# A change to a kernel

A Trainium2 kernel in raw Bass. Each change is traced through the code before it is run; then its result is given, and at the end why.

## The inputs

From the reference program:

~~~python
D_MODEL = 1024
BATCH = 1
SEQ = 512
DEPTH = 2
MIX_WIDTH = D_MODEL
MLA_WIDTH = D_MODEL // 2
SGU_WIDTH = D_MODEL // 4
POOL_WIDTH = D_MODEL // 4
MLA_HEADS = 4
V_HEAD = MLA_WIDTH // MLA_HEADS
QK_NOPE = 64
QK_ROPE = 32
QK_HEAD = QK_NOPE + QK_ROPE
Q_LORA = D_MODEL // 4
KV_LORA = D_MODEL // 8
ROPE_THETA = 10000.0
Q_BLOCK = 128
SGU_HEADS = 4
SGU_HEAD_DIM = SGU_WIDTH // SGU_HEADS
CHUNK = 128
POOL_WINDOWS = (2, 4, 8, 16)
POOL_GROUPS = len(POOL_WINDOWS)
POOL_GROUP_DIM = POOL_WIDTH // POOL_GROUPS
IN_WIDTH = Q_LORA + KV_LORA + QK_ROPE + 2 * SGU_WIDTH + POOL_WIDTH
FFN_HIDDEN = -(-8 * D_MODEL // (3 * 256)) * 256
EPS = 1e-6
HG_HEADS = 4
HG_HEAD_DIM = 128
HG_DIM = HG_HEADS * HG_HEAD_DIM
GLA_HEADS = 4
GLA_DK = 64
GLA_DV = 128
GLA_KDIM = GLA_HEADS * GLA_DK
GLA_VDIM = GLA_HEADS * GLA_DV
GLA_RANK = 16
GLA_TAU = 16.0
LA_CHUNK = 64
NSA_HEADS = 8
NSA_KV_GROUPS = 2
NSA_REP = NSA_HEADS // NSA_KV_GROUPS
NSA_DH = 64
NSA_DIM = NSA_HEADS * NSA_DH
SLC_BLK = 64
def setup_inputs(seed=0):
    out = dict(first_inputs(seed))
    for name, value in second_inputs(seed + 1).items():
        if name != "x":
            out[name + "_2"] = value
    return out
def setup_inputs(seed=0):
    import zlib
    import numpy as np
    out = dict(_drawn_inputs(seed))
    spreads = {}
    factors = {'g_mix_norm': 3.57,
     'g_q_lat': 8.0,
     'g_kv_lat': 4.229,
     'g_q_head': 7.56,
     'g_k_head': 8.0,
     'g_sgu_v': 26.944,
     'b_spatial': 8.0,
     'g_out_mla': 6.026,
     'g_out_sgu': 8.0,
     'g_out_pool': 8.0,
     'g_ffn_norm': 6.457,
     'norm1_g_2': 4.216,
     'hg_lb_2': 8.0,
     'hg_norm_g_2': 44.994,
     'gla_b_2': 4.319,
     'gla_norm_g_2': 43.733,
     'cmp_pos_k_2': 157.688,
     'cmp_pos_v_2': 123.098,
     'cmp_w1_k_2': 10.016,
     'cmp_w2_k_2': 9.751,
     'norm2_g_2': 19.251,
     'final_norm_g_2': 25.788,
     'cmp_w1_v_2': 2.724}
    for name, (base, spread) in spreads.items():
        noise = np.random.default_rng([zlib.crc32(name.encode()), seed]).standard_normal(out[name].shape)
        drawn = base * np.exp(spread * noise) if base else spread * noise
        out[name] = __import__('jax').numpy.asarray(drawn.astype(out[name].dtype))
    for name, factor in factors.items():
        out[name] = (out[name] * factor).astype(out[name].dtype)
    return out
~~~

## The kernel

This version passes the check below. Parts that the changes do not touch are left out, as marked.

~~~python
import math
from contextlib import ExitStack
import numpy as np
import concourse.bass as bass
from concourse import mybir
F32 = mybir.dt.float32
F32R = mybir.dt.float32r
I32 = mybir.dt.int32
U32 = mybir.dt.uint32
ACT = mybir.ActivationFunctionType
ALU = mybir.AluOpType
AX_X = mybir.AxisListType.X
# ... lines 13 to 16 left out
ND = D // P
LAYERS = 2
EPS = 1e-6
NEG = -1e30
TILE = 1024
RING = 3
# ... lines 23 to 25 left out
FFN_TILES = 3 * FB
PER1 = MIX1_TILES + FFN_TILES
PER2 = MIX2_TILES + FFN_TILES
BASE2 = LAYERS * PER1
ALL_TILES = LAYERS * (PER1 + PER2)
# ... lines 31 to 50 left out
class Signal:
    def __init__(self, sem, per, start=0):
        self.sem, self.per, self.start = sem, per, start
    def __call__(self, n, k):
        return self.sem, n * self.per + (self.start + k)
def build(nc, xT, pos, wstream, params, const, outT):
    ctx = ExitStack()
    with ctx:
        def sb(name, shape, dt=F32):
            return ctx.enter_context(nc.sbuf_tensor(name, shape, dt))
        def signal(name, per, start=0):
            return Signal(ctx.enter_context(nc.semaphore(name)), per, start)
        x = sb("x", [P, ND, T])
        ring = sb("ring", [P, RING, TILE])
# ... lines 65 to 73 left out
        ARENA = MIX + ND * T + 4 * TILE
# ... lines 75 to 82 left out
        w_hi = sb("w_hi", [P, 2, TILE], F32R)
        w_lo = sb("w_lo", [P, 2, TILE], F32R)
# ... lines 85 to 103 left out
        W0 = 18848
        prob = view(W0, 2, 1280)
        probT = view(W0 + 2560, 2, 1280)
        ST = [view(W0 + 2048 * i, 4, T) for i in range(2)]
        PS0 = [0, P, 3 * P, 6 * P]
        PT0 = [0, 4 * P, 7 * P, 9 * P]
        sq = view(W0 + 5120, 2, T)
        m1, m1_at = {}, {}
        at = 0
        for name, dims in [("qlat", (2, T)), ("kvlat", (T,)), ("krope", (T,)), ("u", (2, T)), ("v", (NT, 256)),
                           ("pin", (2, T + 16)), ("win_a", (T + 16,)), ("win_b", (T + 16,)), ("qh", (4, T)),
                           ("kh", (4, T)), ("V", (NT, T)), ("mix", (ND, T)), ("win_m", (2, T))]:
            m1[name] = view(at, *dims)
            m1_at[name] = at
            at += int(np.prod(dims))
        assert at <= W0, at
        m1["cos"], m1["sin"] = rope1[:, 0, :], rope1[:, 1, :]
        at = W0
        for name, dims in [("sqlat", (3, T)), ("ta", (T,)), ("tb", (T,)), ("sqkr", (T,))]:
            m1[name] = view(at, *dims)
            m1_at[name] = at
            at += int(np.prod(dims))
        m2 = {}
        at = 0
        for name, dims in [("hq", (4, T)), ("hk", (4, T)), ("hlf", (4, T)), ("hv", (NT, T)), ("hy", (4, T)),
                           ("gq", (2, T)), ("gk", (2, T)), ("glf", (2, T)), ("gv", (NT, T)), ("gy", (4, T)),
                           ("nv", (NT, 256)), ("gate", (NT, 24)), ("hid", (124,)), ("kc", (62,)), ("vc", (128,)),
                           ]:
            m2[name] = view(at, *dims)
            at += int(np.prod(dims))
        assert at <= W0, at
        at = 0
        for name, dims in [("nq", (4, T)), ("ck", (2, T)), ("cv", (2, T)), ("ks", (2, T)), ("kw", (2, T))]:
            m2[name] = view(at, *dims)
            at += int(np.prod(dims))
        nprob = [[view(W0 + 2560 * i + 1280 * e, 1280) for e in range(2)] for i in range(2)]
        nprobT = [view(W0 + 5120, 1280), view(6144, 1280)]
        cm = [view(W0 + 5120 + 256 * i, 2, NT * NCMP) for i in range(2)]
        cm_max, cm_sum, cm_rec = (view(W0 + 6144 + 8 * i, 2, NT) for i in range(3))
        m2["X"] = rope1[:, 0, :]
        m2["Eq"], m2["Ek"] = rope1[:, 1, 0:256], rope1[:, 1, 256:T]
        ropec, ropes = rope2[:, 0, :], rope2[:, 1, :]
        ksl = rope2
        qsl = view(W0 + 4096, 2, T)
        m2["cmpT"] = view(10240, 8, T)
        m2["m"] = view(10240, ND, T)
        m2["sig"] = view(W0, 6, T)
        sgt = view(m1_at["ta"], NT, 256)
        h_tmp = [act_hi[:, j, :] for j in range(ND)]
        mix_hi = [act_hi[:, 12 + j, :] for j in range(ND)]
        m_hi = [act_hi[:, 8 + j, :] for j in range(ND)]
        wo_lo = [act_hi[:, j, :] for j in range(ND)]
        nsq = view(FB * T, ND, T)
# ... lines 157 to 162 stand in the diff
        s_pos = ctx.enter_context(nc.semaphore("positions_loaded"))
        s_par = signal("params_loaded", 16)
        s_rope = ctx.enter_context(nc.semaphore("rope_angles"))
        s_ropea = ctx.enter_context(nc.semaphore("rope_sines"))
        s_out = ctx.enter_context(nc.semaphore("output_stored"))
        x_ready = signal("residual_block_ready", ND)
        n_sq = signal("norm_squares", ND)
        n_ac = signal("norm_squares_added", ND - 2)
        n_ss = signal("norm_sum", 1)
        n_sd = signal("norm_std", 1)
        n_rc = signal("norm_rstd", 1)
        n_rs = signal("norm_rstd_spread", 1)
        n_rp = signal("norm_rstd_copied", 1)
        h_ready = signal("h_block_ready", ND, 1)
        gu_mm = signal("gate_up_product", 2 * FB)
        silu = signal("gate_silu", FB)
        act_ready = signal("ffn_hidden_ready", FB, 3)
        down_mm = signal("down_tile_done", FB - 2)
        down_out = signal("down_block_done", ND)
        gate_s = signal("gate_scaled", FB, 3)
        act_v = signal("ffn_hidden_value", FB)
        act_w = signal("ffn_hidden_scaled", FB)
        act_h = signal("ffn_hidden_high", FB)
        h_h = signal("ffn_input_high", ND)
        w_h = signal("weight_tile_high", FFN_TILES + 1)
        w_split = signal("weight_tile_split", FFN_TILES, RING)
        w_first = signal("last_tile_first_half_split", 1)
        w1_h = signal("mixer1_tile_high", ND)
        w1_split = signal("mixer1_tile_split", ND)
        w2_h = signal("mixer2_tile_high", ZS + 24 + ND)
        w2_split = signal("mixer2_tile_split", ZS + 24 + ND)
        hh_t = signal("h_high_made", ND)
        hh_l = signal("h_low_ready", ND)
        hh_r = signal("h_high_ready", ND)
        wo_h = signal("w_out_input_high", ND)
        wo_r = signal("w_out_input_ready", ND)
        z_mm = signal("z1_product", 22)
        z_out = signal("z1_copied", 22)
        z_sq = signal("z1_squares", 3)
        lat_ss = signal("latent_sum", 2)
        lat_sd = signal("latent_std", 2)
        lat_rc = signal("latent_rstd", 2)
        lat_rs = signal("latent_rstd_spread", 2)
        lat_n = signal("latent_normed", 3)
        hd_sq = signal("head_squares", 9)
        hd_ss = signal("head_sum", 8)
        hd_sd = signal("head_std", 8)
        hd_rc = signal("head_rstd", 8)
        hd_rs = signal("head_rstd_spread", 8)
        hd_n = signal("head_normed", 8)
        hd_rot = signal("head_rotated", 8)
        hd_t = signal("head_rope_parts", 16)
        hd_r = signal("head_roped", 8)
        sg_q = signal("sgu_squares", 1)
        sg_ss = signal("sgu_sumsq", 1)
        sg_sd = signal("sgu_std", 1)
        sg_rs = signal("sgu_rstd", 1)
        sg_w = signal("sgu_weights_masked", 4)
        sg_v = signal("sgu_values_normed", NT)
        sg_mm = signal("sgu_mixed", 2)
        sg_z = signal("sgu_biased", 2)
        sg_g = signal("sgu_gated", 2)
        pw = signal("pool_step", 13)
        pl_m = signal("pool_means", 2)
        pl_mm = signal("pool_product", 2)
        pl_o = signal("pool_out", 2)
        mx_sq = signal("mix_squares", ND)
        mx_ss = signal("mix_sum", 3)
        mx_sd = signal("mix_std", 3)
        mx_rc = signal("mix_rstd", 3)
        mx_rs = signal("mix_rstd_spread", 3)
        mx_n = signal("mix_normed", ND)
        wo_mm = signal("w_out_product", ND)
        def attention_signals(tag, units):
            return {k: signal(f"{tag}_{k}", n * units) for k, n in
                    [("scores", 4), ("maxed", 4), ("exped", 4), ("recip", 1), ("gated", 1), ("scaled", 4),
                     ("turned", 4), ("turned_out", 4), ("pv", 1)]}
        at1 = attention_signals("mla", HEADS1)
        ns_z = signal("nsa_mask_laid", 2)
        ns_s = signal("nsa_pair_scores", 32)
        ns_m = signal("nsa_pair_masked", 32)
        ns_e = signal("nsa_pair_exped", 32)
        ns_w = signal("nsa_pair_weights_step", 16)
        ns_c = signal("nsa_pair_scaled", 8)
        ns_t = signal("nsa_block_turned", 64)
        ns_o = signal("nsa_block_copied", 64)
# ... lines 249 to 321 left out
        def halves(a, m, which):
            return a.rearrange("p (g two m) -> p g two m", two=2, m=m)[:, :, which, :]
# ... lines 324 to 334 left out
        Y = {}
# ... lines 336 to 339 left out
        for name, n, tile in order:
            for i in range(n):
                Y[name, i] = (len(Y), tile)
        YKEYS = list(Y)
# ... lines 344 to 351 left out
        def tile_in(l, base, per, t):
            return slot[t % RING], l * (16 * per // RING) + 16 * ((base + t) // RING + 1)
        FREE1 = [(z_mm, k) for k in (1, 2, 3, 4, 5, 6, 7, 8, 9, 10, 14, 22)] + \
                [(w1_split, j + 1) for j in range(ND)] + ["pad"]
        FREE2 = [(y_mm, k) for k in (*range(1, 11), 12)] + [(w2_split, k + 1) for k in range(ZS)] + \
                [(ch_mm, 1), (ch_mm, 2), (ch_mm, 3), (ch_mm, 4)]
        for i in range(4):
            FREE2 += [(w2_split, ZS + 6 * i + k) for k in range(1, 7)] + \
                     [(br_mm, 6 * i + k) for k in (2, 4, 6)]
        FREE2 += [(w2_split, ZS + 24 + j + 1) for j in range(ND)]
        assert len(FREE1) == MIX1_TILES and len(FREE2) == MIX2_TILES, (len(FREE1), len(FREE2))
        @block.sync
        def _(sp):
            def load(t, r):
                sp.dma_start(ring[:, r, :],
                             wstream[bass.ds(t, 1)].rearrange("a p n -> p (a n)")).then_inc(slot[r], 16)
            def layer(l, nf, base, per, free):
# ... lines 369 to 371 left out
                def wait_product(t):
                    if t < 0:
                        sp.wait_ge(*w_split(nf, t + 1))
                    elif t < mix:
                        if free[t] == "pad":
                            sp.wait_ge(*tile_in(l, base, per, t))
# ... lines 378 to 382 left out
                for t in range(mix + 2 * RING):
                    wait_product(t - RING)
                    load(l * per + (base + t), t % RING)
                with sp.Fori(1, 11) as it:
                    for r in range(6):
                        sp.wait_ge(w_split.sem, nf * FFN_TILES + it * 6 + (w_split.start + r - RING + 1))
                        load(l * per + it * 6 + (base + mix + r), r % RING)
# ... lines 390 to 396 left out
            with sp.Fori(0, LAYERS) as l:
                layer(l, l + LAYERS, BASE2, PER2, FREE2)
# ... lines 399 to 404 left out
        def _(pe):
# ... lines 406 to 424 left out
            def wide(out, r, rhs, n=ND, cols=P, coming=None):
                for k in range(n):
                    if coming is not None:
                        pe.wait_ge(*h_ready(coming, k + 1))
                    last = product(out, ring[:, r, k * P:k * P + cols], rhs[:, k, :], k == 0, k == n - 1)
                return last
            def token_major(out, r, first=0, cols=P, coming=None):
                for m in range(NT):
                    for k in range(ND):
                        if coming is not None and m == 0:
                            pe.wait_ge(*h_ready(coming, k + 1))
                        last = product(out[:, m * cols:(m + 1) * cols], h[:, k, m * P:m * P + P],
                                       ring[:, r, k * P + first:k * P + first + cols], k == 0, k == ND - 1)
                return last
            def halves_product(out, w, k, hi, lo, start, stop):
                ks = slice(k * P, k * P + P)
                product(out, w_hi[:, w, ks], hi, start, False)
                product(out, w_hi[:, w, ks], lo, False, False)
                return product(out, w_lo[:, w, ks], hi, False, stop)
            def w_out(nf, l, split, hi, lo, order):
                for j in range(ND):
                    pe.wait_ge(*split(l, j + 1))
# ... lines 447 to 451 left out
            def ffn(nf, norm_pass):
                def gate_up(g, r, it):
                    for w, (banks, used) in enumerate(((bank[0:3], gate_s), (bank[3:6], act_ready))):
                        pe.wait_ge(w_split.sem, nf * FFN_TILES + it * 6 + (w_split.start + 2 * g + w + 1))
                        pe.wait_ge(used.sem, nf * FB + it * RING + (used.start + g - 2))
# ... lines 457 to 540 left out
            def mixer1(l):
                def z_wait(g, tile=None):
                    if tile is not None:
                        pe.wait_ge(*tile_in(l, 0, PER1, tile))
# ... lines 545 to 553 left out
                for g in range(4):
                    z_wait(g, g)
                    wide(bank[g % 3][:, :], g % RING, h, coming=2 * l if g == 0 else None).then_inc(z_mm.sem, 1)
                for c in range(2):
                    z_wait(4 + c, 4 + c)
                    token_major(bank[(4 + c) % 3], (4 + c) % RING).then_inc(z_mm.sem, 1)
# ... lines 560 to 562 left out
                for g in range(6, 10):
                    z_wait(g, g)
                    wide(bank[g % 3][:, :], g % RING, h).then_inc(z_mm.sem, 1)
                    if g == 6:
                        lat_spread(1)
                def head(i):
# ... lines 569 to 571 left out
                    if i < 4:
                        pe.wait_ge(*lat_n(l, 2))
                        for c in range(2):
                            at = c * 384 + i * QK1
                            last = product(b[0:QK1, :], ring[:, 10 % RING, at:at + QK1], m1["qlat"][:, c, :],
                                           c == 0, c == 1)
                    else:
                        pe.wait_ge(*lat_n(l, 3))
                        at = (i - 4) * NOPE1
                        last = product(b[0:NOPE1, :], ring[:, 11 % RING, at:at + NOPE1], m1["kvlat"])
# ... lines 582 to 600 left out
                def value(m):
                    z_wait(18 + m)
                    product(bank[(18 + m) % 3][:, :], m1["kvlat"][:, m * P:m * P + P],
                            ring[:, 11 % RING, 256:768]).then_inc(z_mm.sem, 1)
# ... lines 605 to 659 left out
            def mixer2(l):
                def project(key, part=None):
                    name, i = key
                    g, tile = Y[key]
# ... lines 664 to 666 left out
                    if name == "gdec":
                        pe.wait_ge(*y_out(l, Y["glr", 0][0] + 1))
                        last = product(b[:, :], par[0:16, PAR2["w_gla"]][:, i * P:i * P + P], ropec[0:16, :])
                    elif name == "glr":
                        pe.wait_ge(*tile_in(l, BASE2, PER2, tile))
                        last = wide(b[0:16, :], tile % RING, h, cols=16)
                    elif name == "ngate":
                        last = token_major(b, tile % RING, 16, 24)
                    elif name in ("hi", "gv", "nv"):
                        pe.wait_ge(*tile_in(l, BASE2, PER2, tile + i))
                        last = token_major(b, (tile + i) % RING, coming=4 + 2 * l if g == 0 else None)
                    else:
                        s = tile + i - 11
                        if part != 1:
                            pe.wait_ge(*w2_split(l, s + 1))
# ... lines 682 to 693 left out
                for u, q, k, lf, heads in LIN:
# ... lines 695 to 698 left out
                    for v in range(10):
                        for head, lo, hi in heads:
                            rows = slice(lo, hi)
                            if v == 0:
                                pe.wait_ge(*(y_out(l, Y["hq", u][0] + 1) if u < 4 else
                                             y_out(l, Y["gq", u - 4][0] + 1)))
# ... lines 705 to 740 left out
                def hidden(n):
                    data, done, posn, b1, b2 = ((m2["cv"], cv_o(l, 3), "pos_v", 6, 3),
                                                (m2["ck"], rp_o(l, 4), "pos_k", 4, 5))[n // 2]
                    if n % 2 == 0:
                        pe.wait_ge(*done)
                    t = 39 + n
                    pe.wait_ge(*tile_in(l, BASE2, PER2, t))
                    for p in range(8 * (n % 2), 8 * (n % 2) + 8):
                        w = ring[:, t % RING, (p % 8) * P:(p % 8) * P + P]
# ... lines 750 to 848 left out
                def merge(it):
                    for r in range(6):
                        if isinstance(it, int) and r == 1:
                            pe.wait_ge(*no_y(l, 4))
                        pe.wait_ge(w2_split.sem, l * w2_split.per + it * 6 + (ZS + r + 1))
                        pe.wait_ge(mg_s.sem, l * 24 + it * 6 + (mg_s.start + r - 2))
                        for k in range(ND):
                            last = halves_product(bank[(r + 2) % 3][:, :], r % 2, k, h_hi[:, k, :], h_lo[:, k, :],
                                                  k == 0, k == ND - 1)
                        last.then_inc(mg_mm.sem, 1)
                        if isinstance(it, int) and r < 4:
                            lin_spread(2 * r)
                            lin_spread(2 * r + 1)
                    if isinstance(it, int):
                        pe.wait_ge(*lo_n(l, 8))
                    for r in range(6):
                        sem, v = tile_in(l, BASE2, PER2, 49 + r // 2)
                        pe.wait_ge(sem, v + it * 48)
                        pe.wait_ge(br_m.sem, l * 24 + it * 6 + (br_m.start + r - 2))
                        y = (m2["hy"], m2["gy"], m2["nq"])[r % 3]
                        for c in range(4):
                            at = (r % 2) * 512 + c * P
                            last = product(bank[3 + r % 3][:, :], ring[:, (49 + r // 2) % RING, at:at + P],
                                           y[:, c, :], c == 0, c == 3)
                        last.then_inc(br_mm.sem, 1)
                merge(0)
                with pe.Fori(1, 4) as it:
                    merge(it)
                w_out(l + LAYERS, l, lambda l, k: w2_split(l, ZS + 24 + k), m_hi, wo_lo, range(ND))
            def lin_pv(l, head):
                pe.wait_ge(*ln_st(l, LIN_PLACED[head]))
                if head > 0:
                    pe.wait_ge(*lo_o(l, head))
                else:
                    pe.wait_ge(*y_out(l, Y["hi", 3][0] + 1))
                if head >= 4:
                    pe.wait_ge(*y_out(l, Y["gv", 3][0] + 1))
                for st in range(NT):
                    last = product(bank[7][:, st * P:T], lin_value(head, st), ST[head % 2][:, st, st * P:T],
                                   st == 0, st == NT - 1)
                last.then_inc(ln_pv.sem, 1)
            def lin_sum(l, head):
                pe.wait_ge(*lo_y(l, head + 1))
                token_sums(bank[7], [(sq[:, head % 2, :], ALL)]).then_inc(lo_ss.sem, 1)
            pe.wait_ge(s_const, 16)
            with pe.Fori(0, LAYERS) as l:
                norm(2 * l)
                mixer1(l)
                ffn(l, 2 * l + 1)
            with pe.Fori(0, LAYERS) as l:
                norm(2 * l + 4)
                mixer2(l)
                ffn(l + LAYERS, 2 * l + 5)
            norm(8)
        @block.gpsimd
# ... lines 904 to 911 stand in the diff
            def mixer1(l):
                for s in range(ND):
                    po.wait_ge(*tile_in(l, 0, PER1, 12 + s))
                    if s < 2:
                        po.wait_ge(*h_ready(2 * l, 1))
                    else:
                        po.wait_ge(*wo_mm(l, s - 1))
                    halves(ring[:, (12 + s) % RING, :], s % 2, w1_h, l * ND + (s + 1), w1_split)
            def mixer2(l):
                def split(s, it=0):
                    if s < ZS:
                        t, dt = 11 + s, 6
                    elif s < ZS + 24:
                        t, dt = 43 + 9 * ((s - ZS) // 6) + (s - ZS) % 6, 9
                    else:
                        t, dt = 79 + s - ZS - 24, 0
                    sem, v = tile_in(l, BASE2, PER2, t)
                    po.wait_ge(sem, v + it * (16 * dt // RING))
                    if s < 2:
                        po.wait_ge(*h_ready(4 + 2 * l, 1))
                    elif s < 6:
                        po.wait_ge(*y_mm(l, WHOLE + s - 1))
                    elif s < ZS + 2:
                        po.wait_ge(y_mm.sem, l * y_mm.per + it * 6 + (WHOLE + s + 1))
                    elif s < ZS + 26:
# ... lines 937 to 950 stand in the diff
                    for s in range(ZS + 2, ZS + 8):
                        split(s, it)
                for s in range(ZS + 20, ZS + 24 + ND):
                    split(s)
            def ffn(l, nf, base, mix, per):
                def split(s, it=0):
                    raw, w = ring[:, (mix + s) % RING, :], s % 2
                    sem, v = tile_in(l, base, per, mix + s)
                    po.wait_ge(sem, v + it * 32)
                    if s < 2:
                        po.wait_ge(*wo_mm(nf, ND - 1 + s))
                    elif s < 2 * FB + 2:
                        po.wait_ge(gu_mm.sem, nf * gu_mm.per + it * 6 + (s - 1))
                    else:
                        po.wait_ge(down_mm.sem, nf * down_mm.per + it * 6 + (s - 2 * FB - 1))
                    if s < FFN_TILES - 1:
                        halves(raw, w, w_h, nf * w_h.per + it * 6 + (s + 1), w_split)
                    else:
                        for n, done in enumerate((w_first, w_split)):
                            c = slice(n * TILE // 2, (n + 1) * TILE // 2)
                            times_one(w_hi[:, w, c], raw[:, c], TILE // 2).then_inc(w_h.sem, 1)
                            po.wait_ge(*w_h(nf, FFN_TILES + n))
                            po.tensor_tensor(w_lo[:, w, c], raw[:, c], w_hi[:, w, c].bitcast(F32), ALU.subtract)\
                                .then_inc(done.sem, 1)
                for s in range(2):
                    split(s)
                with po.Fori(0, 7) as it:
                    for s in range(2, 8):
                        split(s, it)
                for s in range(44, 46):
                    split(s)
                with po.Fori(0, 3) as it:
                    for s in range(46, 52):
                        split(s, it)
                for s in range(64, 66):
                    split(s)
            po.wait_ge(s_const, 16)
            po.sem_inc(w_split.sem, w_split.start)
            with po.Fori(0, LAYERS) as l:
                mixer1(l)
                ffn(l, l, 0, MIX1_TILES, PER1)
            with po.Fori(0, LAYERS) as l:
                mixer2(l)
                ffn(l, l + LAYERS, BASE2, MIX2_TILES, PER2)
        @block.scalar
        def _(sc):
            def eps(rows, name="eps"):
                return C(name, rows)
            def std(out, b, scale, done, eps_name="eps"):
                sc.activation(out, b[:, 0:NT], ACT.Sqrt, bias=eps(ALL, eps_name), scale=scale).then_inc(done.sem, 1)
            ALL = slice(0, P)
            def norm(n):
                for j in range(ND):
# ... lines 1004 to 1007 left out
            def ffn(n, nf, gains):
                for j in range(ND):
                    sc.wait_ge(*x_ready(n, j + 1))
                    sc.activation(h_hi[:, j, :], x[:, j, :], ACT.Copy, scale=gains[:, j:j + 1]).then_inc(h_h.sem, 1)
# ... lines 1012 to 1015 left out
                sc.activation(rstd[:, 0, :], bank[6][:, :], ACT.Copy).then_inc(n_rp.sem, 1)
# ... lines 1017 to 1032 left out
            def turned_copies(s, l, u):
                if u >= 2:
                    sc.wait_ge(*s["pv"](l, u - 1))
                for st in range(NT):
                    c = NT * u + st
                    sc.wait_ge(*s["turned"](l, c + 1))
                    sc.activation(probT[:, u % 2, PT0[st]:PT0[st] + (NT - st) * P],
                                  bank[(7, 2)[c % 2]][:, 0:(NT - st) * P], ACT.Copy).then_inc(s["turned_out"].sem, 1)
            def mixer1(l):
# ... lines 1042 to 1044 left out
                for g in range(3):
# ... lines 1046 to 1048 left out
                    sc.activation(dst, bank[g][:, :], ACT.Copy).then_inc(z_out.sem, 1)
                sc.wait_ge(*z_mm(l, 4))
                sc.activation(m1["sqkr"][64:96, :], bank[0][64:96, :], ACT.Square).then_inc(hd_sq.sem, 1)
                sc.activation(m1["krope"][64:96, :], bank[0][64:96, :], ACT.Copy).then_inc(z_out.sem, 1)
                for c in range(2):
                    sc.wait_ge(*z_mm(l, 5 + c))
                    sc.activation(m1["v"][:, :, c * P:c * P + P],
                                  bank[(4 + c) % 3][:, :].rearrange("p (m n) -> p m n", m=NT), ACT.Copy)\
                        .then_inc(z_out.sem, 1)
                    lat_rstd(c)
                for g in range(6, 10):
                    sc.wait_ge(*z_mm(l, g + 1))
                    dst = m1["u"][:, g - 6, :] if g < 8 else m1["pin"][:, g - 8, 16:16 + T]
                    sc.activation(dst, bank[g % 3][:, :], ACT.Copy).then_inc(z_out.sem, 1)
# ... lines 1063 to 1067 left out
                for i in range(8):
# ... lines 1069 to 1074 left out
                    sc.activation((m1["qh"] if i < 4 else m1["kh"])[rows, i % 4, :], bank[g % 3][rows, :], ACT.Copy)\
# ... lines 1076 to 1079 left out
                for m in range(NT):
                    sc.wait_ge(*z_mm(l, 19 + m))
                    sc.activation(m1["V"][:, m, :], bank[(18 + m) % 3][:, :], ACT.Copy).then_inc(z_out.sem, 1)
# ... lines 1083 to 1085 left out
                for b in range(2):
                    col = par[:, PAR1["pool_scale"]][:, b:b + 1]
                    sc.wait_ge(*pl_mm(l, b + 1))
                    sc.activation(h[:, 6 + b, :], bank[5 + b][:, :], ACT.Square, scale=col).then_inc(mx_sq.sem, 1)
                    sc.activation(m1["mix"][:, 6 + b, :], bank[5 + b][:, :], ACT.Copy, scale=col)\
                        .then_inc(pl_o.sem, 1)
                def mix_rstd(i):
                    sc.wait_ge(*mx_ss(l, i + 1))
                    std(four(mx_std, i), bank[(3, 4, 3)[i]], (1 / 256, 1 / 256, 1 / 512)[i], mx_sd)
                mix_rstd(0)
                mix_rstd(1)
                for u in range(HEADS1 + 1):
                    if u < HEADS1:
                        exps(at1, l, u)
                    if u >= 1:
                        w = u - 1
                        turned_copies(at1, l, w)
                        sc.wait_ge(*at1["pv"](l, w + 1))
                        sc.activation(h[:, w, :], bank[w % 2][:, :], ACT.Square).then_inc(mx_sq.sem, 1)
                        sc.activation(m1["mix"][:, w, :], bank[w % 2][:, :], ACT.Copy).then_inc(o1_out.sem, 1)
                for n, c in enumerate(MIX_ORDER):
                    if n == 4:
                        mix_rstd(2)
                    sc.wait_ge(*mx_n(l, n + 1))
                    sc.activation(mix_hi[c], m1["mix"][:, c, :], ACT.Copy).then_inc(wo_h.sem, 1)
            def mixer2(l):
                def copy_out(key):
                    name, i = key
                    g = Y[key][0]
                    b = y_bank(g)
                    sc.wait_ge(*y_mm(l, g + 1))
                    tok = b[:, :].rearrange("p (m n) -> p m n", m=NT)
                    cols = slice(i * P, i * P + P)
                    if name == "hf":
                        sc.activation(m2["hk"][:, i, :], b[:, :], ACT.Sigmoid, scale=-1.0)
                        last = sc.activation(m2["hlf"][:, i, :], b[:, :], ACT.Sigmoid)
                    elif name == "glr":
                        last = sc.activation(ropec[0:16, :], b[0:16, :], ACT.Copy)
                    elif name == "ngate":
                        last = sc.activation(m2["gate"].rearrange("p m n -> p (m n)"), b[:, 0:NT * 24], ACT.Sigmoid)
                    elif name == "gdec":
                        col = par[:, PAR2["gla_b"]][:, i:i + 1]
                        sc.activation(m2["gk"][:, i, :], b[:, :], ACT.Abs, bias=col).then_inc(gl_s.sem, 1)
                        last = sc.activation(m2["glf"][:, i, :], b[:, :], ACT.Identity, bias=col)
                    elif name == "hq":
                        last = sc.activation(m2["hq"][:, i, :], b[:, :], ACT.Silu)
                    elif name in ("hi", "gv", "nv"):
                        last = sc.activation(m2[{"hi": "hv"}.get(name, name)][:, :, cols], tok, ACT.Copy)
                    elif name in ("gq", "nq"):
                        last = sc.activation(m2[name][:, i, :], b[:, :], ACT.Copy, scale=0.125)
                    else:
                        if name == "gk":
                            sc.wait_ge(*gl_d(l, i + 1))
                        dst = {"hog": "hy", "gog": "gy", "gk": "gk", "nkc": "ck", "nks": "ks", "nkw": "kw", "nvc": "cv"}[name]
                        last = sc.activation(m2[dst][:, i, :], b[:, :], ACT.Copy)
                    last.then_inc(y_out.sem, 1)
# ... lines 1142 to 1147 stand in the diff
                for j in range(ND):
                    sc.activation(h_hi[:, j, :], h_tmp[j].bitcast(F32), ACT.Copy).then_inc(hh_r.sem, 1)
                for key in YKEYS[WHOLE:BEFORE - 4]:
                    copy_out(key)
                for i in range(2):
                    sc.wait_ge(*gl_s(l, i + 1))
                    sc.activation(m2["gk"][:, i, :], m2["gk"][:, i, :], ACT.Exp, scale=-1.0).then_inc(gl_s.sem, 1)
                for i in range(4):
                    sc.wait_ge(*hf_f(l, 2 * i + 2))
                    sc.activation(m2["hlf"][:, i, :], m2["hlf"][:, i, :], ACT.Ln).then_inc(hf_l.sem, 1)
                for i in range(2):
                    sc.wait_ge(*gl_s(l, i + 3))
                    sc.activation(m2["gk"][:, i, :], m2["gk"][:, i, :], ACT.Ln, bias=1.0).then_inc(gl_s.sem, 1)
                for key in YKEYS[BEFORE - 4:BEFORE]:
                    copy_out(key)
                def out_copy(hd):
                    if hd >= 2:
                        sc.wait_ge(*lo_ss(l, hd - 1))
                    sc.wait_ge(*ln_pv(l, hd + 1))
                    sc.activation(sq[:, hd % 2, :], bank[7][:, :], ACT.Square).then_inc(lo_sq.sem, 1)
                def out_sum(hd):
                    sc.wait_ge(*lo_ss(l, hd + 1))
                    sc.activation(four(lo_var, hd), bank[7][:, 0:NT], ACT.Copy).then_inc(lo_o.sem, 1)
                landed = None
                for u, q, k, lf, heads in LIN:
                    if u >= 4:
                        for head, _, _ in LIN[u - 1][4]:
                            out_copy(head)
                            out_sum(head)
                    for v in range(10):
                        m = (1 << v) >> 1
                        if v >= 1:
                            if v == 1:
                                sc.wait_ge(*(hf_l(l, u + 1) if u < 4 else gl_f(l, u - 3)))
                                if u > 0:
                                    sc.wait_ge(*ln_q(l, 9 * u))
                            else:
                                sc.wait_ge(*ln_p(l, 8 * u + v - 1))
                                sc.wait_ge(*ln_q(l, 9 * u + v - 1))
                            sc.activation(compact(m2["Eq"], m), halves(lf, m, 1), ACT.Exp).then_inc(ln_e.sem, 1)
                        if v >= 2:
                            sc.wait_ge(*ln_x(l, 8 * u + v - 1))
                            if 8 * u + v - 2 > 0:
                                sc.wait_ge(*ln_k(l, 8 * u + v - 2))
# ... lines 1192 to 1197 stand in the diff
                            sc.wait_ge(*y_out(l, Y["hog" if u == 1 else "gog", 3][0] + 1))
                            sc.activation(gates, gates, ACT.Silu).then_inc(og_s.sem, 1)
                        if 0 < u < 4 and v == 4:
                            out_copy(u - 1)
                        if 0 < u < 4 and v == 7:
                            out_sum(u - 1)
                for head, _, _ in LIN[-1][4]:
                    out_copy(head)
                    out_sum(head)
                sc.wait_ge(*lo_o(l, 8))
                sc.activation(lo_std, lo_var, ACT.Sqrt, bias=eps(ALL), scale=1 / P).then_inc(lo_sd.sem, 1)
                for kv, (b1, b2) in enumerate(((6, 3), (4, 5))):
                    sc.wait_ge(*ch_mm(l, 2 * kv + 2))
                    sc.activation(small[:, 40 + kv:41 + kv], bank[b2][:, 0:1], ACT.Copy).then_inc(ch_b.sem, 1)
                    sc.wait_ge(*ch_b(l, kv + 1))
                    sc.activation(m2["hid"][:, 62 * (1 - kv):62 * (1 - kv) + 62], bank[b1][:, 0:62], ACT.Gelu_apprx_tanh,
                                  bias=small[:, 40 + kv:41 + kv]).then_inc(ch_g.sem, 1)
                sc.wait_ge(*cc_mm(l, 1))
                sc.activation(m2["vc"][0:NCMP, :], bank[1][0:NCMP, 0:P], ACT.Copy).then_inc(cc_o.sem, 1)
                sc.wait_ge(*cc_mm(l, 2))
                sc.activation(m2["kc"], bank[0][:, 0:62], ACT.Copy).then_inc(cc_o.sem, 1)
                for p in range(5):
                    if p < 4:
                        sc.wait_ge(*cs_d(l, p + 1))
                        sc.activation(cm[p % 2], cm[p % 2], ACT.Exp).then_inc(cs_e.sem, 1)
                    for hd in range(2 * p - 2, 2 * p) if p else ():
                        sc.wait_ge(*cs_t(l, hd + 1))
                        sc.activation(m2["cmpT"][0:NCMP, hd, :], bank[4 + hd % 2][0:NCMP, :], ACT.Copy)\
                            .then_inc(cs_o.sem, 1)
                def pair_out(j):
                    sc.wait_ge(*ns_v(l, 2 * j + 2))
                    sc.activation(m2["nq"][:, j, :], bank[j % 2][:, :], ACT.Copy).then_inc(no_y.sem, 1)
                for w in range(10):
                    if w < 8:
                        for t in range(NT):
                            sc.wait_ge(*ns_m(l, NT * w + t + 1))
                            for e in range(2):
                                c = 8 * (w % 2) + 4 * e + t
                                p_ = nprob[w % 2][e][:, PS0[t]:PS0[t] + (t + 1) * P]
                                last = sc.activation(p_, p_, ACT.Exp, bias=small[:, c:c + 1], scale=-1.0,
                                                     accum_out=small[:, 16 + c:17 + c])
                            last.then_inc(ns_e.sem, 1)
                    if 1 <= w < 9:
                        if w >= 2:
                            sc.wait_ge(*ns_v(l, w - 1))
                        if w >= 3 and w % 2 == 1:
                            pair_out((w - 3) // 2)
                        for st in range(NT):
                            for e in range(2):
                                sc.wait_ge(*ns_t(l, 8 * (w - 1) + 2 * st + e + 1))
                                sc.activation(nprobT[e][:, PT0[st]:PT0[st] + (NT - st) * P],
                                              bank[6 + e][:, 0:(NT - st) * P], ACT.Copy).then_inc(ns_o.sem, 1)
                pair_out(3)
# ... lines 1251 to 1256 left out
                for j in range(ND):
                    sc.activation(m_hi[j], m2["m"][:, j, :], ACT.Copy).then_inc(wo_h.sem, 1)
# ... lines 1259 to 1277 left out
        def _(ve):
# ... lines 1279 to 1282 left out
            def inverse(done, out=rstd4, a=std4):
                ve.reciprocal(out, a).then_inc(done.sem, 1)
# ... lines 1285 to 1312 left out
            def ffn(n, nf):
                ve.wait_ge(*n_sd(n, 1))
                inverse(n_rc)
                def hidden(g, r, it):
                    ve.wait_ge(*n_rp(nf, 1))
                    ve.wait_ge(gu_mm.sem, nf * gu_mm.per + it * 6 + (2 * g + 1))
                    ve.wait_ge(act_ready.sem, nf * FB + it * RING + (act_ready.start + g - 2))
                    mul(sil[:, r, :], bank[r][:, :], rstd[:, 0, :]).then_inc(gate_s.sem, 1)
                    ve.wait_ge(silu.sem, nf * FB + it * RING + (g + 1))
                    ve.wait_ge(gu_mm.sem, nf * gu_mm.per + it * 6 + (2 * g + 2))
# ... lines 1323 to 1362 left out
            def mixer1(l):
# ... lines 1364 to 1430 left out
                low, high = slice(0, 64), slice(64, P)
                step(ve.memset(m1["pin"][:, :, 0:16], 0.0))
                ve.wait_ge(*z_out(l, 10))
                for b in range(2):
# ... lines 1435 to 1438 left out
                    if b == 0:
                        step(add(B[high, 3:W], A[high, 3:W], A[high, 1:W - 2]))
                    else:
                        step(add(B[:, 3:W], A[:, 3:W], A[:, 1:W - 2]))
                        step(add(A[:, 7:W], B[:, 7:W], B[:, 3:W - 4]))
                        step(add(B[high, 15:W], A[high, 15:W], A[high, 7:W - 8]))
# ... lines 1445 to 1450 left out
                assert steps[0] == pw.per, steps[0]
# ... lines 1452 to 1487 left out
            def mixer2(l):
# ... lines 1489 to 1496 left out
                for i in range(4):
                    lb, om = lbt[:, 32 + i:33 + i], lbt[:, 36 + i:37 + i]
                    kk, f = m2["hk"][:, i, :], m2["hlf"][:, i, :]
                    ve.wait_ge(*y_out(l, Y["hf", i][0] + 1))
# ... lines 1501 to 1544 left out
                for u, q, k, lf, heads in LIN:
# ... lines 1546 to 1552 left out
                    for v in range(1, 10):
# ... lines 1554 to 1558 left out
                        if v == 1 and u >= 4:
                            ve.wait_ge(*y_out(l, Y["gq", u - 4][0] + 1))
                        elif v == 1:
                            ve.wait_ge(*y_out(l, Y["hq", u][0] + 1))
                        mul(halves(qo, m, 1), halves(q, m, 1), compact(m2["Eq"], m)).then_inc(ln_q.sem, 1)
                        if v >= 2:
                            ve.wait_ge(*ln_f(l, 8 * u + v - 1))
                            mul(halves(ko, m, 0), halves(k, m, 0), compact(m2["Ek"], m)).then_inc(ln_k.sem, 1)
                        if v <= 8:
                            if v > 1:
                                ve.wait_ge(*ln_p(l, 8 * u + v - 1))
                            add(halves(X, m, 0), halves(X, m, 0), ends(lf, m, 1)).then_inc(ln_x.sem, 1)
                            ve.wait_ge(*ln_x(l, 8 * u + v))
                            add(halves(lf, m, 1), halves(lf, m, 1), ends(lf, m, 0)).then_inc(ln_p.sem, 1)
# ... lines 1573 to 1754 left out
def constants(hg_lb, final_norm_g):
# ... lines 1756 to 1791 left out
    count = np.minimum(np.arange(1, 17)[None, None], wins[:, :, None])
    c[:, CONST["invcount"]] = (1 / count).transpose(1, 0, 2).reshape(P, 32)
# ... lines 1794 to 1807 left out
def pad_tiles(a):
    out = np.zeros((a.shape[0], P, TILE), np.float32)
    out[:, :, :a.shape[2]] = a
    return out
def ffn_tiles(gate, up, down):
    g, u = column_tiles(gate), column_tiles(up)
    return [np.stack([g, u], 1).reshape(2 * FB, P, TILE), down.reshape(FB, P, D)]
def stream1(w_in, w_q_up, w_kv_up, w_out, gate, up, down):
# ... lines 1816 to 1820 left out
    return np.concatenate([
        column_tiles(w_in[:, :384]), column_tiles(rope), column_tiles(w_in[:, 672:928]),
        column_tiles(w_in[:, 416:672]), column_tiles(w_in[:, 928:1184]), pad_tiles(q_up), pad_tiles(kv),
        column_tiles(w_out), np.zeros((1, P, TILE), np.float32), *ffn_tiles(gate, up, down)])
def stream2(w_in, w1_k, w1_v, branches, w_out, gate, up, down):
# ... lines 1826 to 1834 left out
    out += [w.reshape(2, 8, P, P).transpose(0, 2, 1, 3).reshape(2, P, TILE) for w in (w1_v, w1_k)]
    mg = column_tiles(s["mgate"]).reshape(3, ND, P, TILE)
    br = np.stack([w.reshape(4, P, ND, P).transpose(2, 1, 0, 3).reshape(ND, P, 512) for w in branches], 1)
    for i in range(0, ND, 2):
        out.append(mg[:, i:i + 2].transpose(1, 0, 2, 3).reshape(6, P, TILE))
        out.append(br[i:i + 2].reshape(3, 2, P, 512).transpose(0, 2, 1, 3).reshape(3, P, TILE))
# ... lines 1841 to 1898 left out
~~~

## The check

Each version is built for the chip and then run in the instruction-level simulator with its race detector on. The run must end, and the outputs must be finite and agree with the reference within bounds. A version can fail by a data race, a semaphore race, a deadlock, NaN or inf, wrong values, a read of memory that it has not written, or a refusal by the build. The simulator fills memory that was never written with NaN and refuses most reads of bytes that still belong to an earlier tile. The race detector takes semaphore waits and drains, with what follows from them, as order. Queue order serves between TensorE's matmuls and transposes, except in the row-tile case below; on another engine it does not order a compute instruction's write after an earlier compute instruction's read, whatever the distance. It also counts as data races, when nothing orders them, two engines on one PSUM bank and 32-partition quadrant, reads included; two matmuls from different row tiles of one tiling mode into one bank and quadrant; and two Pool instructions in which different Q7 cores both read or both write the same 16 partitions, the cores being counted from each operand's start partition. A wait on an engine's compute instruction covers its earlier compute instructions. Most reads of SBUF or PSUM bytes last written under another tensor's name are refused, padding included.

## Change 1, to the kernel above

~~~diff
--- before.py
+++ after.py
@@ -157,6 +157,7 @@
         def out_bank(j):
             return bank[(j + 6) % 8]
         ZS = 28
+        BY_ACT = 10
         slot = [ctx.enter_context(nc.semaphore(f"weights_in_slot{r}")) for r in range(RING)]
         s_const = ctx.enter_context(nc.semaphore("constants_loaded"))
         s_x0 = [ctx.enter_context(nc.semaphore(f"x_loaded{i}")) for i in range(ND // 2)]
@@ -904,8 +905,9 @@
         def _(po):
             def times_one(out, a, n):
                 return po.tensor_tensor(out, a, C("ones")[:, 0:1].broadcast_to([P, n]), ALU.mult)
-            def halves(raw, w, high, count, done):
-                times_one(w_hi[:, w, :], raw, TILE).then_inc(high.sem, 1)
+            def halves(raw, w, high, count, done, by_act=False):
+                if not by_act:
+                    times_one(w_hi[:, w, :], raw, TILE).then_inc(high.sem, 1)
                 po.wait_ge(high.sem, count)
                 po.tensor_tensor(w_lo[:, w, :], raw, w_hi[:, w, :].bitcast(F32), ALU.subtract)\
                     .then_inc(done.sem, 1)
@@ -937,14 +939,12 @@
                         po.wait_ge(mg_mm.sem, l * mg_mm.per + it * 6 + (s - ZS - 1))
                     else:
                         po.wait_ge(*wo_mm(l + LAYERS, s - ZS - 25))
-                    halves(ring[:, t % RING, :], s % 2, w2_h, l * w2_h.per + it * 6 + (s + 1), w2_split)
-                for s in range(6):
+                    halves(ring[:, t % RING, :], s % 2, w2_h, l * w2_h.per + it * 6 + (s + 1), w2_split, BY_ACT <= s < ZS)
+                for s in range(10):
                     split(s)
                 with po.Fori(0, 3) as it:
-                    for s in range(6, 12):
+                    for s in range(10, 16):
                         split(s, it)
-                for s in range(24, ZS):
-                    split(s)
                 split(ZS)
                 split(ZS + 1)
                 with po.Fori(0, 3) as it:
@@ -1142,6 +1142,9 @@
                 for j in range(ND):
                     sc.wait_ge(*h_ready(4 + 2 * l, j + 1))
                     sc.activation(h_tmp[j], h[:, j, :], ACT.Copy).then_inc(hh_t.sem, 1)
+                def high(s):
+                    sc.wait_ge(*tile_in(l, BASE2, PER2, 11 + s))
+                    sc.activation(w_hi[:, s % 2, :], ring[:, (11 + s) % RING, :], ACT.Copy).then_inc(w2_h.sem, 1)
                 for key in YKEYS[:WHOLE]:
                     copy_out(key)
                 sc.wait_ge(*hh_l(l, ND))
@@ -1192,6 +1195,9 @@
                             sc.activation(compact(m2["Ek"], m), halves(m2["X"], m, 0), ACT.Exp).then_inc(ln_f.sem, 1)
                         if landed is not None:
                             copy_out(landed)
+                            s = Y[landed][1] + landed[1] - 11 + 2
+                            if s < ZS:
+                                high(s)
                         landed = FILL[u, v][0] if (u, v) in FILL and FILL[u, v][1] == 1 else None
                         if (u, v) in ((1, 4), (4, 8)):
                             gates = m2["hy" if u == 1 else "gy"].rearrange("p a b -> p (a b)")
~~~

### Trace

1. Hunks in order.
 - `BY_ACT = 10` is a new constant.
 - `halves` gains `by_act`, which skips the `times_one` into `w_hi` and its increment of `high.sem`.
 - The mixer 2 call passes `BY_ACT <= s < ZS`. The Pool loops become 0..9, then three trips of 10..15 with `it`. The separate 24..27 loop is gone.
 - ScalarE gains `high(s)`, which waits for tile 11+s, copies a ring slot into `w_hi[:, s % 2, :]` and increments `w2_h`.
 - In the LIN loop, `copy_out(landed)` is followed by `high(s)` with `s = Y[landed][1] + landed[1] - 11 + 2`, when `s < ZS`.

2. Pool loop coverage. Trips 0, 1 and 2 of `range(10, 16)` stand for s = 10..15, 16..21 and 22..27, so with 0..9 all 28 splits are done once. `sem, v = tile_in(...)` with `it * (16 * 6 // 3)` adds 32 per trip. Six tiles over three slots are two loads per slot, or 32, so the wait counts agree. The slot `t % RING` and the half `s % 2` both repeat with period 6. The flag uses the static s in 10..15, always true here. At `split(ZS)` s = 28, so the flag is false and Pool makes that high itself. The removed 24..27 waits are covered by trip 2 (22..27). This part is sound.

3. Which keys feed `high`? The line defining `order`, `WHOLE`, `BEFORE` and `FILL` is left out. The printed waits fix part of it. For s = 2 to 5 Pool waits `WHOLE + s - 1`, and from s = 6 `WHOLE + s + 1`. Product s-2 therefore ends at count WHOLE+s-1 up to product 3, and two more keys lie in front of product 4. Those fit the two `gdec` keys, which take no tile. `YKEYS[WHOLE:BEFORE - 4]` would then be four `hf` and two `gdec`, and the last four before LIN products 4..7. Products 8..27 land in the LIN loop, so `high` is called for s = 10..27 in order. The constant 10 matches this reading. Landed 26 and 27 give 28 and 29, which `if s < ZS` drops.

4. Write after read on `w_hi`. For `high(10)` the old content of half 0 is product 8's. `copy_out(landed)` begins with `sc.wait_ge(*y_mm(l, g + 1))` for that same product 8, so PE has finished reading. Pool's subtraction for s = 8 read the half too, but PE's product waited `w2_split(l, s + 1)`, so it is ordered. The last trip, `high(27)`, follows product 25 likewise.

5. Read of the ring. `high(s)` waits `tile_in(l, BASE2, PER2, 11 + s)`. The slot is reloaded only after `(w2_split, k + 1)` for that tile, which Pool raises after waiting on `w2_h`. Both engines only read the slot meanwhile. The ScalarE copy from F32 to F32R in SBUF has the form of an ordinary activation with cast; each operand starts at an element multiple. No PSUM is involved.

6. Deadlock? `high(10)` needs tile 21. SP's load of tile 21 waits `free[18]`, which is `w2_split` count 8, that is Pool's s = 7. At s = 27 tile 38 waits `free[35]`, count 25, s = 24. Pool reaches s = 24 once ScalarE has made high 24, two calls earlier. PE's project of s = 10 waits split 10, which needs `high(10)`, which needs product 8 and tile 21. No cycle shows.

7. The semaphore `w2_h` now has two incrementers. Pool's wait is `po.wait_ge(high.sem, count)` with count `l * per + it*6 + s + 1`. In layer 0, Pool raises it for s = 0..9, to 10; ScalarE then raises 11..28. Question: is ScalarE's increment for s = 10 ordered behind Pool's increment for s = 9 and Pool's wait for 10?

8. Facts needed. Pool, s = 9: waits tile 20 and y_mm for product 7, issues `times_one(w_hi[:, 1, :], ...)` with an increment, then waits `w2_h >= 10`. ScalarE, `high(10)`: waits y_mm for product 8, then tile 21. Product 8 required `w2_split` count 9, so Pool's split 8 is complete; split 9 is not required. Tile 21 was loaded after split 7, by step 6. Neither wait implies Pool's s = 9.

9. Could another ScalarE wait imply it? In the iteration where key 8 is copied, ScalarE waits `ln_p`, `ln_q`, `ln_x` and `ln_k` of earlier VectorE work. The printed VectorE waits there are `y_out`, `ln_e`-side and `ln_f` counts, none of Pool's. PE waits split 9 only when it starts product 9, in a fill after product 8's second part, while ScalarE's copy of key 8 needs just product 8's y_mm. VectorE's lines 1554 to 1558 are left out; they would have to wait on Pool's split 9, or on work behind it such as PE's product 9, to close this, though VectorE then trails iterations already issued. Nothing printed closes it.

10. Consequence. With `w2_h` at 9, a slow Pool at s = 9 lets ScalarE's copy for s = 10 raise it to 10. Pool's wait for 10 is then met by the wrong increment, and the subtraction for s = 9 may read `w_hi[:, 1, :]` before `times_one` has finished. The Trainium skill says that a Pool instruction's completion gates only waiters on its semaphore and that Q7 cores run ahead on their own. In the usual timing Pool, free from split 8 on, finishes the high of s = 9 before product 8 and its copy are over, so values would come out right. The increment is nevertheless unordered with the wait.

11. Other boundary: s = 27 to 28. Pool waits for 28 before issuing its own high of 28, so all eighteen ScalarE increments are in. In layer 1, Pool's first increments follow its wait for the whole of layer 0; the same fault at s = 9 recurs with an offset. Among ScalarE's own increments the order is that of one engine, and Pool's waits for 11..28 can be met only by the intended ones once Pool's ten are in.

12. Weighing. Coverage, slots, buffer reuse and liveness hold. The one fault is at the handover: the wait for 10 on `w2_h` can be met by either Pool's ninth-split high or ScalarE's first. The detector should report this as a semaphore race, whatever the timing; a data race on `w_hi` half 1 is its companion. The forecast is a semaphore race, with some doubt because the FILL and VectorE lines are not shown.

Verdict before the run: it fails with a semaphore race (chance of passing: 22 in 100).

### Result

The version failed with a semaphore race.

~~~text
SemaphoreRace: Activation (I-9662) increments semaphore 137:mixer2_tile_high from 10 to 11 and is not ordered after Pool (I-8426)'s wait for it >= 10, which can be met by Pool (I-8422) (incremented it to 10) and also by this update: on hardware the wait may pass after either.
~~~

## Why change 1 failed

Another version passed the same check. Against the failing version:

~~~diff
--- before.py
+++ after.py
@@ -190,7 +190,8 @@
         w_first = signal("last_tile_first_half_split", 1)
         w1_h = signal("mixer1_tile_high", ND)
         w1_split = signal("mixer1_tile_split", ND)
-        w2_h = signal("mixer2_tile_high", ZS + 24 + ND)
+        w2_h = signal("mixer2_tile_high", 42)
+        w2_a = signal("mixer2_tile_high_by_scalar", 18)
         w2_split = signal("mixer2_tile_split", ZS + 24 + ND)
         hh_t = signal("h_high_made", ND)
         hh_l = signal("h_low_ready", ND)
@@ -939,7 +940,9 @@
                         po.wait_ge(mg_mm.sem, l * mg_mm.per + it * 6 + (s - ZS - 1))
                     else:
                         po.wait_ge(*wo_mm(l + LAYERS, s - ZS - 25))
-                    halves(ring[:, t % RING, :], s % 2, w2_h, l * w2_h.per + it * 6 + (s + 1), w2_split, BY_ACT <= s < ZS)
+                    halves(ring[:, t % RING, :], s % 2, w2_a if BY_ACT <= s < ZS else w2_h,
+                           l * (18 if BY_ACT <= s < ZS else 42) + it * 6 + (s + 1 - (0 if s < BY_ACT else BY_ACT if s < ZS else 18)),
+                           w2_split, BY_ACT <= s < ZS)
                 for s in range(10):
                     split(s)
                 with po.Fori(0, 3) as it:
@@ -1144,7 +1147,7 @@
                     sc.activation(h_tmp[j], h[:, j, :], ACT.Copy).then_inc(hh_t.sem, 1)
                 def high(s):
                     sc.wait_ge(*tile_in(l, BASE2, PER2, 11 + s))
-                    sc.activation(w_hi[:, s % 2, :], ring[:, (11 + s) % RING, :], ACT.Copy).then_inc(w2_h.sem, 1)
+                    sc.activation(w_hi[:, s % 2, :], ring[:, (11 + s) % RING, :], ACT.Copy).then_inc(w2_a.sem, 1)
                 for key in YKEYS[:WHOLE]:
                     copy_out(key)
                 sc.wait_ge(*hh_l(l, ND))
~~~

The rule comes from the message: an increment that could meet a wait must be ordered after that wait, or after the increments that the wait counted, unless it is meant for it.

`w2_h` gained a second incrementer. Pool's `times_one(...).then_inc(high.sem, 1)` raises it for s = 0..9, and ScalarE's `high(s)` raises it from s = 10. At s = 9 Pool's I-8422 takes it to 10 and `po.wait_ge(high.sem, count)`, I-8426, waits for 10. ScalarE's I-9662 takes it from 10 to 11. That is `high(10)`, which waits only for tile 21 (its load waits for split 7) and for product 8 (which needs split 8). Neither follows Pool's increment or its wait in split 9. Coming first, it would lift 9 to 10.

The repair gives ScalarE its own `w2_a`, with counts 1 to 18 per layer, and leaves `w2_h` to Pool with 42. That sums to the former 60. `by_act` waits move to `w2_a`. This is a cure: each wait now has one incrementing engine. In the passing kernel Pool alone raised `w2_h`.

On a chip (not run) the wait could pass early. Both Pool instructions start at the same partition, so the same core handles each. Harm is unclear.

The trace in hindsight. Steps 7 to 9 decided it: the handover at count 10, with `high(10)` ordered only behind product 8 and tile 21. The message confirms the wait and the increment.

Step 6 is false in "two calls earlier": `high(24)` is three calls before `high(27)`. Its conclusion stands. Step 9 misstates the printed VectorE waits: they are `y_out`, `ln_f`, `ln_p` and `ln_x`, and no wait on `ln_e` is printed there; none of them is Pool's, so its point stands.

Step 3 guessed the key order from counts, and step 9 left lines 1554 to 1558 open; the result closes that doubt, since no unseen wait orders the pair. The companion data race of steps 10 and 12 was not reported; the passing version has separate semaphores, so the early pass cannot occur there. Step 10's skill hazard concerns a different core's partitions, while this pair shares a core.

To carry over. When some of the increments on a counted semaphore move to a second engine, check at the handover that the new engine's first increment is ordered after the old engine's last wait on it or after the increments that this wait counted, or give the new engine its own semaphore.
